# Two-layer trunk: gated linear attention, latent softmax attention and MLPs

A Trainium2 kernel in raw Bass, and a series of changes to it. Each change is traced through the code, then its result is given.

The kernel keeps activations feature-major in SBUF and forms its weight-unit products from split weights: the scalar engine writes `w_hi`, the vector engine writes the remainder `w_lo`, and `mm3` issues three matmuls. Weight units pass through two `stage` slots and four split slots, handed on by `stage_in`, `hi_ready`, `lo_ready` and `tile_done`. The first layer's linear attention walks the list `SLOTS`: each slot may project one tile, decay levels of one pack, run score groups, and issue the delayed `outputs`, `head_sum` and gating of earlier heads. Projections alternate between two PSUM banks, while `misc` is passed between users through the list `misc_read`. Every engine runs its own instruction stream, so all order across engines comes from semaphore counts.

## The inputs

The reference program's inputs, by name, type and shape:

~~~text
x: float32 [1, 512, 1024]
positions: int32 [1, 512]
norm_gains: float32 [2, 4, 1024]
ev_w_in: float32 [1, 1024, 3600]
hg_lb_table: float32 [2, 512]
gla_w_gate: float32 [1, 16, 256]
gla_b_gate: float32 [1, 256]
hg_out_norm: float32 [1, 128]
gla_out_norm: float32 [1, 128]
ev_w_out: float32 [1, 1024, 1024]
od_w_in: float32 [1, 1024, 704]
mla_q_norm: float32 [1, 384]
mla_w_uq: float32 [1, 384, 1536]
mla_kv_norm: float32 [1, 256]
mla_w_ukv: float32 [1, 256, 2048]
od_w_out: float32 [1, 1024, 1024]
mlp_w1: float32 [2, 1024, 4096]
mlp_w2: float32 [2, 4096, 1024]
~~~

## The kernel

This version passes the check below. Parts that the changes do not touch are left out, as marked.

~~~python
from contextlib import ExitStack
import concourse.bass as bass
from concourse import mybir
ALU = mybir.AluOpType
ACT = mybir.ActivationFunctionType
F32 = mybir.dt.float32
F32R = mybir.dt.float32r
I32 = mybir.dt.int32
AX_X = mybir.AxisListType.X
P = 128
T = 512
D = 1024
KD = D // P
NT = T // P
F = 4 * D
GROUPS = F // D
EPS = 1e-6
EXP_MAX = -87.0
HEADS = 4
GLA_DK = 64
GATE_RANK = 16
GATE_TEMP = 16.0
LEVELS = 7
PAIRS = 7
Q_RANK_T, KV_RANK_T = 3, 2
MLA_HEADS = 8
NOPE, ROPE, VDIM = 128, 64, 128
SCALE = float(NOPE + ROPE) ** -0.5
MASKED = -1e30
HQ, HF, HI, HG, GQ, GK, GV, GR, GA = 0, 512, 1024, 1536, 2048, 2304, 2560, 3072, 3584
V_LB, V_BG, V_HGN, V_GLN, V_QN, V_KVN, V_ROWS = 64, 72, 74, 75, 76, 79, 81
STAGE, SPLIT = 2, 4
UNIT = KD * P
TWO_PI_A, TWO_PI_B, TWO_PI_C = 6.28125, 0.0019350051879882812, 3.0199159819567e-07
MAGIC = 12582912.0
PI_IN = 3.1415925
def trunk(nc, x, positions, norm_gains, ev_w_in, hg_lb_table, gla_w_gate, gla_b_gate, hg_out_norm,
          gla_out_norm, ev_w_out, od_w_in, mla_q_norm, mla_w_uq, mla_kv_norm, mla_w_ukv, od_w_out,
          mlp_w1, mlp_w2, rope_const, out):
    PACKS = [("gla", 0), ("gla", 1), ("hg", 0), ("hg", 1), ("hg", 2), ("hg", 3)]
    HEAD = [4, 5, 6, 7, 0, 1, 2, 3]
    PACK_OF = [0, 0, 1, 1, 2, 3, 4, 5]
    FIRST = [0, 2, 4, 5, 6, 7]
    def gate_col(o):
        return GR + (HEAD[o] - 4) * P if HEAD[o] >= 4 else HG + HEAD[o] * P
    def key_tiles(p):
        kind, a = PACKS[p]
        if kind == "gla":
            return [(("k", p), GK + a * P), (("q", p), GQ + a * P), (("z", p), None)]
        return [(("f", p), HF + a * P), (("q", p), HQ + a * P)]
    def value_tiles(p):
        kind, a = PACKS[p]
        return [(("v", o), (GV + (HEAD[o] - 4) * P) if kind == "gla" else HI + a * P)
                for o in range(8) if PACK_OF[o] == p]
    GATES = [(), (), (0, 1), (2, 3), (4,), (5,), (6, 7), ()]
    SLOTS = []
    for st in range(8):
        values = value_tiles(st - 1) if 1 <= st < 7 else []
        turned = [(("w", o), None) for (_, o), _ in values]
        keys = key_tiles(st) if st < 6 else []
        gates = [(("g", o), gate_col(o)) for o in GATES[st]]
        todo = values + (keys or gates)[:1] + turned + (keys + gates)[1:]
        items = [(st - 1, lv) for lv in range(LEVELS + 2)] if 1 <= st < 7 else []
        groups = [(o, c) for o in range(8) if PACK_OF[o] == st - 2 for c in range(NT)] if st >= 2 else []
        todo = todo or [(None, None)] * NT
        long_ = [i for i, (tile, col) in enumerate(todo) if col is not None or tile is None]
        n = len(long_)
        for i, (tile, col) in enumerate(todo):
            a, b = (long_.index(i), long_.index(i) + 1) if i in long_ else (0, 0)
            SLOTS.append((tile, col, items[a * len(items) // n:b * len(items) // n],
                          groups[a * len(groups) // n:b * len(groups) // n],
                          st if i == len(todo) - 1 and st < 6 else None))
    SLOTS += [(None, None, [], [], None)] * 4
    OUTPUTS, SQUARES, SUMS, MIXES = [[[] for _ in SLOTS] for _ in range(4)]
    pending = []
    for i, (tile, col, _, groups, _) in enumerate(SLOTS):
        if col is not None or tile is None:
            OUTPUTS[i] = pending
            pending = groups
            for o, c in OUTPUTS[i]:
                if c == NT - 1:
                    SQUARES[i].append(o)
    square_slot = [i for i in range(len(SLOTS)) for _ in SQUARES[i]] + [len(SLOTS) - 2]
    for o in range(8):
        gap = min(square_slot[o + 1] - square_slot[o], 3)
        MIXES[square_slot[o] + gap].append(o)
        SUMS[square_slot[o] + gap - 1].append(o)
    def rows(w, c0, c1):
        return w[:, c0:c1].rearrange("(k p) c -> p k c", p=P)
    units = []
    tile_of_unit = []
    tile_no = {}
    unit_no = {}
    def add_tile(name, unit=None):
        tile_no[name] = len(tile_no)
        if unit is not None:
            tile_of_unit[unit] = tile_no[name]
    def add_unit(name, loads):
        unit_no[name] = len(units)
        units.append(loads)
        tile_of_unit.append(None)
        return unit_no[name]
# ... lines 103 to 112 left out
    def add_mlp(layer):
        for g in range(GROUPS):
            for m in range(2 * KD):
                add_tile(("mlp", layer, g, m), add_unit(("mlp", layer, g, m), None))
# ... lines 117 to 156 left out
    def unit_size(u):
        return UNIT if units[u] is None else units[u][0][0][0] * units[u][0][0][1]
    with ExitStack() as ctx:
        def sb(name, shape, dt=F32, scope=ctx):
            return scope.enter_context(nc.sbuf_tensor(name, shape, dt))
        def sem(name):
            return ctx.enter_context(nc.semaphore(name))
# ... lines 164 to 206 left out
        GATE_SLOTS = 6
# ... lines 208 to 221 left out
        bank = [ctx.enter_context(nc.psum_tensor(f"bank{b}", [P, T], F32)) for b in range(2)]
        pp = [ctx.enter_context(nc.psum_tensor(f"pp{b}", [P, 8, P], F32)) for b in range(2)]
        po = ctx.enter_context(nc.psum_tensor("po", [P, T], F32))
        misc = ctx.enter_context(nc.psum_tensor("misc", [P, T], F32))
# ... lines 226 to 264 left out
        def says(name, s, value):
            read[tile_no[name]] = (s, value)
# ... lines 267 to 287 left out
        def wait_read(eng, n):
            eng.wait_ge(*read[n])
        def wait_bank(eng, n, i=None):
            if i is None:
                if n >= 2:
                    wait_read(eng, n - 2)
            else:
                s, value = read[n - 2]
                eng.wait_ge(s, value + KD * (i - 1))
        def wait_tile(eng, n, i=0):
            eng.wait_ge(tile_done, n + 1 + 16 * i)
        def split_high(act, u, i=0):
            if u >= n_units:
                return
            act.wait_ge(stage_in[u % STAGE], loaded[u] + 16 * (16 // STAGE) * i)
            if u >= SPLIT:
                act.wait_ge(tile_done, tile_of_unit[u - SPLIT] + 1 + 16 * i)
            n = unit_size(u)
            nc.scalar.copy(w_hi[:, u % SPLIT, 0:n], stage[:, u % STAGE, 0:n]).then_inc(hi_ready, 1)
        def split_low(dve, u, i=0):
            if u >= n_units:
                return
            dve.wait_ge(hi_ready, u + 1 + 16 * i)
            n = unit_size(u)
            nc.vector.tensor_tensor(w_lo[:, u % SPLIT, 0:n], stage[:, u % STAGE, 0:n],
                                    w_hi[:, u % SPLIT, 0:n].bitcast(F32), ALU.subtract).then_inc(lo_ready, 1)
        AHEAD_HI, AHEAD_LO = SPLIT, SPLIT - 1
        class Chain:
            def __init__(self, eng, s):
                self.eng, self.sem, self.n = eng, s, 0
            def link(self, ins, i=0, per=0):
                self.n += 1
                ins.then_inc(self.sem, 1)
                self.eng.wait_ge(self.sem, self.n + per * i)
        def halves(ap, L):
            return ap.rearrange("p (b h j) -> p b h j", h=2, j=L)
        def gain(layer, n, k):
            c = (layer * 4 + n) * KD + k
            return vec[:, c:c + 1]
# ... lines 327 to 332 left out
            def stage_free(u, i=0):
                if u >= STAGE:
                    sp.wait_ge(hi_ready, u - STAGE + 1 + 16 * i)
                    sp.wait_ge(lo_ready, u - STAGE + 1 + 16 * i)
            def load(u):
                stage_free(u)
                for shape, c0, c1, src in units[u]:
                    size = shape[0] * shape[1]
                    slot = stage[:, u % STAGE, 0:size].rearrange("p (k c) -> p k c", k=shape[0])
                    if c0 is None:
                        dst = slot[:, c1, :].rearrange("p (h c) -> p h c", c=P)
                    else:
                        dst = slot[:, :, c0:c1]
                    sp.dma_start(dst, src).then_inc(stage_in[u % STAGE], 16)
# ... lines 347 to 373 left out
        def _(pool):
# ... lines 375 to 382 left out
            for lv in range(2, LEVELS):
                L = 64 >> lv
# ... lines 385 to 392 left out
            for p in range(len(PACKS)):
                pool.wait_ge(b_ready, p + 1)
                for lv in range(LEVELS + 1):
                    item = p * (LEVELS + 2) + lv
                    if item >= 3:
                        pool.wait_ge(xl_ready, item - 2)
                    L = 64 >> lv
                    if lv < LEVELS:
                        ref = halves(b_sb[:, :], L)[:, :, 0, L - 1:L]
                    else:
                        L = P // 2
# ... lines 404 to 416 left out
        def _(act):
            ch = Chain(act, act_chain)
            small = [(0, norm_gains.rearrange("l n (k p) -> (l n k) p", p=P)),
                     (V_LB, hg_lb_table.rearrange("r (h p) -> (r h) p", p=P)),
                     (V_BG, gla_b_gate.rearrange("e (k p) -> (e k) p", p=P)),
                     (V_HGN, hg_out_norm), (V_GLN, gla_out_norm),
                     (V_QN, mla_q_norm.rearrange("e (k p) -> (e k) p", p=P)),
                     (V_KVN, mla_kv_norm.rearrange("e (k p) -> (e k) p", p=P))]
            for r, src in small:
                act.dma_start(vrows[r:r + src.shape[0], :], src).then_inc(vec_in, 16)
            act.dma_start(w_gate[:, :], gla_w_gate[0]).then_inc(vec_in, 16)
            act.dma_start(ropec[:, :], rope_const).then_inc(vec_in, 16)
            def inv_rms(src, width, slot, ready):
                ch.link(nc.scalar.activation(rinv[:, slot, :], src, ACT.Ln, bias=eps[:, 0:1], scale=1.0 / width))
                nc.scalar.activation(rinv[:, slot, :], rinv[:, slot, :], ACT.Exp, scale=-0.5).then_inc(ready, 1)
            def pre_norm(j, xs, hs):
                for k in range(KD):
                    act.wait_ge(x_ready, xs + k + 1)
                    if k >= 2:
                        act.wait_ge(sq_used[j], k - 1)
                    nc.scalar.activation(sq[:, k % 2, :], xT[:, k, :], ACT.Square).then_inc(sq_ready[j], 1)
                act.wait_ge(sq_used[j], KD)
                inv_rms(misc[:, :], D, 0, r_ready[j])
                for k in range(KD):
                    act.wait_ge(h_f32, hs + k + 1)
                    nc.scalar.copy(h_hi[:, k, :], tmp[:, k % 2, :]).then_inc(h_high, 1)
            def y_square(j, ys, m):
                act.wait_ge(y_ready[j], ys + m + 1)
                if m >= 2:
                    act.wait_ge(sq_used[j], m - 1)
                nc.scalar.activation(sq[:, m % 2, :], y[:, m, :], ACT.Square).then_inc(sq_ready[j], 1)
            def post_norm(j):
                act.wait_ge(sq_used[j], KD)
                inv_rms(misc[:, :], D, 1, r_ready[j])
            def pump(u, i=0):
                split_high(act, u + AHEAD_HI, i)
            nc.scalar.preload_act_table_set("natural_log_exp_and_others")
            act.wait_ge(consts_ready, 4)
            act.wait_ge(vec_ready, 2)
            nc.scalar.activation(lbt[:, 1:3, :], lbt[:, 1:3, :], ACT.Exp).then_inc(vec_ready, 1)
            for u in range(AHEAD_HI):
                split_high(act, u)
            pre_norm(0, 0, 0)
            n = tile_no[("ga", 0)]
            wait_tile(act, n)
            nc.scalar.copy(ga_t[:, :], bank[n % 2][0:GATE_RANK, :]).then_inc(ga_ready, 1)
            pump(unit_no[("ga", 0)])
            def decay(p, lv):
                s = 1.0 if PACKS[p][0] == "hg" else 1.0 / GATE_TEMP
                item = p * (LEVELS + 2) + lv
                d = dec[:, item % 3, :]
                if lv <= LEVELS:
                    act.wait_ge(d_ready, p * (LEVELS + 1) + lv + 1)
                if lv < LEVELS:
                    v = halves(d, 64 >> lv)
                    nc.scalar.activation(v[:, :, 0, :], v[:, :, 0, :], ACT.Exp, scale=-s).then_inc(e_ready, 1)
                    nc.scalar.activation(v[:, :, 1, :], v[:, :, 1, :], ACT.Exp, scale=s).then_inc(e_ready, 1)
                elif lv == LEVELS:
                    nc.scalar.activation(d, d, ACT.Exp, scale=-s).then_inc(e_ready, 1)
                    if p >= 2:
                        act.wait_ge(state_ready, p - 1)
                    last = b_sb[:, :].rearrange("p (c j) -> p c j", j=P)[:, :, P - 1]
                    nc.scalar.activation(e_last[:, p % 2, :], last, ACT.Exp, scale=s).then_inc(e_ready, 1)
                else:
                    act.wait_ge(xl_ready, item - 2)
                    nc.scalar.activation(d, b_sb[:, :], ACT.Exp, scale=s).then_inc(e_ready, 1)
            def sigmoid(t, clamped, ready):
                act.wait_ge(*clamped)
                ch.link(nc.scalar.activation(t, t, ACT.Exp, scale=-1.0))
                ch.link(nc.scalar.activation(t, t, ACT.Ln, bias=1.0))
                nc.scalar.activation(t, t, ACT.Exp, scale=-1.0).then_inc(ready, 1)
            def evacuate(what, i):
                n = tile_no[(what, i)]
                ps = bank[n % 2][:, :]
                wait_tile(act, n)
                if what in ("q", "k") and i >= 3:
                    act.wait_ge(p_done, NT * FIRST[i - 2])
                if what == "f":
                    sigmoid(t_f[:, :], (f_clamped, i - 1), f_sig)
                elif what == "g":
                    sigmoid(t_g[:, :], (g_clamped, i + 1), g_sig)
                elif what == "q":
                    scale = 1.0 if PACKS[i][0] == "hg" else GLA_DK ** -0.5
                    nc.scalar.activation(qs[i % 3], ps, ACT.Copy, scale=scale).then_inc(q_ready, 1)
                    if PACKS[i][0] == "hg":
                        act.wait_ge(f_gate, i + 1)
                        nc.scalar.activation(t_f[:, :], t_f[:, :], ACT.Ln).then_inc(f_log, 1)
                elif what == "k":
                    nc.scalar.activation(ks[i % 3], ps, ACT.Copy).then_inc(k_ready, 1)
                elif what == "v":
                    if i >= 4:
                        act.wait_ge(o_done, i - 3)
                    nc.scalar.activation(vbuf[:, i % 4, :], ps, ACT.Copy).then_inc(v_raw, 1)
                elif what == "w":
                    nc.scalar.activation(vbuf[:, i % 4, :], ps, ACT.Copy).then_inc(v_ready, 1)
                elif what == "z":
                    if i >= 1:
                        act.wait_ge(b_ready, i)
                    bg = vec[:, V_BG + i:V_BG + i + 1]
                    nc.scalar.activation(t_f[:, :], ps, ACT.Identity, bias=bg).then_inc(z_read, 1)
                    act.wait_ge(z_read, i + 1)
                    ch.link(nc.scalar.activation(t_g[:, :], t_f[:, :], ACT.Abs))
                    ch.link(nc.scalar.activation(t_g[:, :], t_g[:, :], ACT.Exp, scale=-1.0))
                    nc.scalar.activation(t_g[:, :], t_g[:, :], ACT.Ln, bias=1.0).then_inc(f_log, 1)
            def head_square(o):
                act.wait_ge(o_done, o + 1)
                if o >= 1:
                    act.wait_ge(o_sum, o)
                    act.wait_ge(mix_ready, o)
                nc.scalar.activation(sq[:, 0, :], po[:, :], ACT.Square).then_inc(o_sq, 1)
                nc.scalar.activation(sq[:, 1, :], po[:, :], ACT.Copy).then_inc(o_read, 1)
            def head_norm(o):
                act.wait_ge(o_sum, o + 1)
                if o >= 1:
                    act.wait_ge(mix_f32, o)
                inv_rms(misc[:, :], P, 0, o_rinv)
            def head_high(o):
                act.wait_ge(mix_f32, o + 1)
                nc.scalar.copy(a_hi[:, HEAD[o], :], sq[:, 1, :]).then_inc(mix_high, 1)
# ... lines 536 to 554 left out
            def linear_out(name, j):
                for m in range(KD):
                    if m >= 1:
                        y_square(j, 0, m - 1)
                    wait_tile(act, tile_no[(name, m)])
                    pump(unit_no[(name, m)])
                y_square(j, 0, KD - 1)
                post_norm(j)
# ... lines 563 to 619 left out
            def q_evacuate(a):
                if a == 1:
                    act.wait_ge(rope_ready, 1)
                for hh in range(2):
                    n = tile_no[("qn", a, hh)]
                    wait_tile(act, n)
                    nc.scalar.activation(qn[:, a % 2, hh, :], bank[n % 2][:, :], ACT.Copy,
                                         scale=SCALE).then_inc(qn_ready, 1)
                pump(unit_no[("qn", a)])
                wait_tile(act, tile_no[("qr", a, 1)])
                pump(unit_no[("qr", a)])
            def att_out(h):
                act.wait_ge(pv_done, h + 1)
                nc.scalar.copy(a_hi[:, h, :], po[:, :]).then_inc(att_high, 1)
            q_evacuate(0)
            for j in range(4 * MLA_HEADS + 2):
                if j % 8 == 0 and j // 8 + 1 < MLA_HEADS // 2:
                    q_evacuate(j // 8 + 1)
                if j < 4 * MLA_HEADS:
                    width = (j % 4 + 1) * P
                    act.wait_ge(nmax_ready, j + 1)
                    nc.scalar.activation(prob[:, j % 3, 0:width], s_bank[j % 3][:, 0:width], ACT.Exp,
                                         bias=stat[:, 0, j:j + 1], accum_out=stat[:, 1, j:j + 1]).then_inc(prob_exp, 1)
                if j >= 6 and j % 4 == 2:
                    att_out(j // 4 - 1)
# ... lines 645 to 649 left out
        def _(dve):
            ch = Chain(dve, dve_chain)
            def pump(u, i=0):
                split_low(dve, u + AHEAD_LO, i)
            def pre_norm(j, layer, which, hs):
                dve.wait_ge(r_ready[j], 1)
                for k in range(KD + 1):
                    if 2 <= k < KD:
                        dve.wait_ge(h_ready, hs + k - 1)
                    if k < KD:
                        nc.vector.scalar_tensor_tensor(out=tmp[:, k % 2, :], in0=xT[:, k, :], scalar=gain(layer, which, k),
                                                       in1=rinv[:, 0, :], op0=ALU.mult, op1=ALU.mult).then_inc(h_f32, 1)
                    if k >= 1:
                        dve.wait_ge(h_high, hs + k)
                        nc.vector.tensor_tensor(h_lo[:, k - 1, :], tmp[:, (k - 1) % 2, :],
                                                h_hi[:, k - 1, :].bitcast(F32), ALU.subtract).then_inc(h_ready, 1)
                dve.wait_ge(h_ready, hs + KD)
            def post_norm(j, layer, which):
                dve.wait_ge(r_ready[j], 1)
                for k in range(KD):
                    ch.link(nc.vector.scalar_tensor_tensor(out=y[:, k, :], in0=y[:, k, :], scalar=gain(layer, which, k),
                                                           in1=rinv[:, 1, :], op0=ALU.mult, op1=ALU.mult))
                    nc.vector.tensor_tensor(xT[:, k, :], xT[:, k, :], y[:, k, :], ALU.add).then_inc(x_ready, 1)
# ... lines 673 to 675 left out
            t0, t1 = vec[:, V_LB:V_LB + HEADS], vec[:, V_LB + HEADS:V_LB + 2 * HEADS]
            ch.link(nc.vector.tensor_tensor(lbt[:, 0, :], t0, t1, ALU.max))
            ch.link(nc.vector.tensor_tensor(lbt[:, 1, :], t0, lbt[:, 0, :], ALU.subtract))
            nc.vector.tensor_tensor(lbt[:, 2, :], t1, lbt[:, 0, :], ALU.subtract).then_inc(vec_ready, 1)
            dve.wait_ge(vec_ready, 3)
            ch.link(nc.vector.tensor_tensor(lbt[:, 0, :], lbt[:, 1, :], lbt[:, 2, :], ALU.add))
            ch.link(nc.vector.reciprocal(lbt[:, 3, :], lbt[:, 0, :]))
            ch.link(nc.vector.tensor_tensor(lbt[:, 4, :], lbt[:, 1, :], lbt[:, 3, :], ALU.mult))
            ch.link(nc.vector.tensor_scalar(lbt[:, 5, :], lbt[:, 4, :], -1.0, 1.0, ALU.mult, ALU.add))
            for b in range(2):
                nc.vector.memset(pp[b][:, 0, :], 0.0).then_inc(p_zero, 1)
            for k in range(KD):
                n = tile_no[("x", k)]
                wait_tile(dve, n)
                nc.vector.tensor_copy(xT[:, k, :], bank[n % 2][:, :]).then_inc(x_ready, 1)
            for u in range(AHEAD_LO):
                split_low(dve, u)
            pre_norm(0, 0, 0, 0)
            wait_tile(dve, tile_no[("ga", 0)])
            pump(unit_no[("ga", 0)])
            def decayed(p, lv):
                item = p * (LEVELS + 2) + lv
                q, k, e, x_ = qs[p % 3], ks[p % 3], dec[:, item % 3, :], xls[p % 2]
                done = p * (2 * LEVELS + 3) + 2 * lv
                dve.wait_ge(e_ready, done + 2 if lv <= LEVELS else done + 1)
                if lv < LEVELS:
                    L = 64 >> lv
                    nc.vector.tensor_tensor(halves(x_[:, lv, :], L)[:, :, 0, :], halves(k, L)[:, :, 0, :],
                                            halves(e, L)[:, :, 0, :], ALU.mult)
                    nc.vector.tensor_tensor(halves(x_[:, lv, :], L)[:, :, 1, :], halves(q, L)[:, :, 1, :],
                                            halves(e, L)[:, :, 1, :], ALU.mult).then_inc(xl_ready, 1)
                elif lv == LEVELS:
                    if p >= 1:
                        dve.wait_ge(ket_done, p)
                    nc.vector.tensor_tensor(ke[:, :], k, e, ALU.mult).then_inc(xl_ready, 1)
                else:
                    if p >= 2:
                        dve.wait_ge(o_done, FIRST[p - 1])
                    nc.vector.tensor_tensor(qes[p % 2], q, e, ALU.mult).then_inc(xl_ready, 1)
            def clamp(what, i):
                n = tile_no[(what, i)]
                wait_tile(dve, n)
                if what == "f":
                    dve.wait_ge(b_ready, i)
                    nc.vector.tensor_scalar(t_f[:, :], bank[n % 2][:, :], EXP_MAX, None, ALU.max).then_inc(f_clamped, 1)
                else:
                    dve.wait_ge(f_gate, 2)
                    if i >= 1:
                        dve.wait_ge(gate_ready, i)
                    nc.vector.tensor_scalar(t_g[:, :], bank[n % 2][:, :], EXP_MAX, None, ALU.max).then_inc(g_clamped, 1)
            def evacuate(what, i):
                n = tile_no[(what, i)]
                if what == "f":
                    a = PACKS[i][1]
                    dve.wait_ge(f_sig, i - 1)
                    ch.link(nc.vector.tensor_scalar(t_f[:, :], t_f[:, :], lbt[:, 5, a:a + 1], lbt[:, 4, a:a + 1],
                                                    ALU.mult, ALU.add))
                    nc.vector.tensor_scalar(ks[i % 3], t_f[:, :], -1.0, 1.0, ALU.mult, ALU.add).then_inc(f_gate, 1)
                elif what == "g":
                    dve.wait_ge(g_sig, i + 1)
                    if i >= GATE_SLOTS:
                        dve.wait_ge(mix_f32, i - GATE_SLOTS + 1)
                    nc.vector.tensor_tensor(y[:, i % GATE_SLOTS, :], bank[n % 2][:, :], t_g[:, :],
                                            ALU.mult).then_inc(gate_ready, 1)
                elif what == "z":
                    dve.wait_ge(f_log, i + 1)
                    nc.vector.scalar_tensor_tensor(out=t_f[:, :], in0=t_f[:, :], scalar=0.0, in1=t_g[:, :],
                                                   op0=ALU.min, op1=ALU.subtract).then_inc(f_gate, 1)
                else:
                    wait_tile(dve, n)
            def cumulate(p):
                dve.wait_ge(f_log, p + 1)
                dve.wait_ge(f_gate, p + 1)
                for c in range(NT):
                    s = slice(c * P, (c + 1) * P)
                    ins = nc.vector.tensor_tensor_scan(b_sb[:, s], ones[:, :], t_f[:, s], 0.0, ALU.mult, ALU.add)
                ins.then_inc(b_ready, 1)
            def head_gate(o):
                dve.wait_ge(o_rinv, o + 1)
                g = V_HGN if HEAD[o] < 4 else V_GLN
                ch.link(nc.vector.scalar_tensor_tensor(out=sq[:, 1, :], in0=sq[:, 1, :], scalar=vec[:, g:g + 1],
                                                       in1=rinv[:, 0, :], op0=ALU.mult, op1=ALU.mult))
                dve.wait_ge(gate_ready, o + 1)
                nc.vector.tensor_tensor(sq[:, 1, :], sq[:, 1, :], y[:, o % GATE_SLOTS, :], ALU.mult).then_inc(mix_f32, 1)
            def head_low(o):
                dve.wait_ge(mix_high, o + 1)
                nc.vector.tensor_tensor(a_lo[:, HEAD[o], :], sq[:, 1, :], a_hi[:, HEAD[o], :].bitcast(F32),
                                        ALU.subtract).then_inc(mix_ready, 1)
            def update_state(p):
                dve.wait_ge(kv_done, p + 1)
                kv = misc[:, 0:(NT - 1) * P].rearrange("p (c d) -> p c d", c=NT - 1)
                ch.link(nc.vector.tensor_copy(state[:, 0, :], kv[:, 0, :]))
                for cc in range(1, NT - 1):
                    ins = nc.vector.scalar_tensor_tensor(
                        out=state[:, cc, :], in0=state[:, cc - 1, :], scalar=e_last[:, p % 2, cc:cc + 1],
                        in1=kv[:, cc, :], op0=ALU.mult, op1=ALU.add)
                    if cc < NT - 2:
                        ch.link(ins)
                ins.then_inc(state_ready, 1)
            def group(o, c):
                idx = o * NT + c
                pm = tmp[:, :, :].rearrange("p a t -> p (a t)")[:, 0:PAIRS * P]
                dve.wait_ge(p_done, idx + 1)
                if idx >= 1:
                    dve.wait_ge(a_ready, idx)
                nc.vector.tensor_tensor(pm, pp[idx % 2][:, 0:PAIRS, :].rearrange("p l t -> p (l t)"),
                                        masks[:, :, :].rearrange("p l t -> p (l t)"), ALU.mult).then_inc(p_read, 1)
                dve.wait_ge(p_read, idx + 1)
                nc.vector.tensor_reduce(a_sb[:, idx % 4, :], pm.rearrange("p (l t) -> p t l", l=PAIRS),
                                        AX_X, ALU.add).then_inc(a_ready, 1)
                if c == 1 and FIRST[PACK_OF[o]] == o:
                    update_state(PACK_OF[o])
            for i, (tile, col, items, groups, end) in enumerate(SLOTS):
                if tile is not None:
                    if tile[0] in "fg":
                        clamp(*tile)
                    if col is not None:
                        wait_tile(dve, tile_no[tile])
                        pump(unit_no[tile])
                    evacuate(*tile)
                for o in MIXES[i]:
                    head_gate(o)
                for p, lv in items:
                    decayed(p, lv)
                if end is not None:
                    cumulate(end)
                for o in MIXES[i]:
                    head_low(o)
                for o, c in groups:
                    group(o, c)
            def linear_out(name, j):
                for m in range(KD):
                    n = tile_no[(name, m)]
                    wait_tile(dve, n)
                    nc.vector.tensor_copy(y[:, m, :], bank[n % 2][:, :]).then_inc(y_ready[j], 1)
                    pump(unit_no[(name, m)])
                    if name == "eo":
                        n = tile_no[("x2", m)]
                        wait_tile(dve, n)
                        nc.vector.tensor_copy(xT[:, m, :], bank[n % 2][:, :]).then_inc(x2_ready, 1)
# ... lines 816 to 870 left out
            def latents():
                order = ((3, V_KVN, 1), (4, V_KVN + 1, 1), (0, V_QN, 0), (1, V_QN + 1, 0), (2, V_QN + 2, 0))
                for j in range(6):
# ... lines 874 to 880 left out
                    if j >= 1:
                        k = order[j - 1][0]
                        dve.wait_ge(h_high, 3 * KD + j)
                        nc.vector.tensor_tensor(h_lo[:, k, :], tmp[:, (j - 1) % 2, :], h_hi[:, k, :].bitcast(F32),
                                                ALU.subtract).then_inc(h_ready, 1)
            def rotate(n_plain, n_swapped, scale, dst, ready, done):
                wait_tile(dve, n_plain)
                nc.vector.scalar_tensor_tensor(out=dst, in0=bank[n_plain % 2][:, :], scalar=scale, in1=cosd[:, :],
                                               op0=ALU.mult, op1=ALU.mult).then_inc(rot_read, 1)
                wait_tile(dve, n_swapped)
                if done:
                    dve.wait_ge(ready, done)
                nc.vector.scalar_tensor_tensor(out=ang[:, :], in0=bank[n_swapped % 2][:, :], scalar=scale, in1=sind[:, :],
                                               op0=ALU.mult, op1=ALU.mult).then_inc(rot_read, 1)
                wait_read(dve, n_swapped)
                nc.vector.tensor_tensor(dst, dst, ang[:, :], ALU.add).then_inc(ready, 1)
            for m in (5, 6):
                n = tile_no[("oi", m)]
# ... lines 899 to 911 left out
            def q_evacuate(a):
                wait_tile(dve, tile_no[("qn", a, 1)])
                pump(unit_no[("qn", a)])
                rotate(tile_no[("qr", a, 0)], tile_no[("qr", a, 1)], SCALE, qr[:, a % 2, :], qr_ready, a)
                pump(unit_no[("qr", a)])
            def att_out(h):
                dve.wait_ge(att_high, h + 1)
                nc.vector.tensor_tensor(a_lo[:, h, :], po[:, :], a_hi[:, h, :].bitcast(F32),
                                        ALU.subtract).then_inc(att_ready, 1)
            dve.wait_ge(rope_ready, 1)
            q_evacuate(0)
            for j in range(4 * MLA_HEADS + 2):
                if j % 8 == 0 and j // 8 + 1 < MLA_HEADS // 2:
                    q_evacuate(j // 8 + 1)
                if j < 4 * MLA_HEADS:
                    width = (j % 4 + 1) * P
                    dve.wait_ge(s_done, j + 1)
                    nc.vector.tensor_reduce(stat[:, 0, j:j + 1], s_bank[j % 3][:, 0:width], AX_X, ALU.max,
                                            negate=True).then_inc(nmax_ready, 1)
                if 1 <= j <= 4 * MLA_HEADS:
                    i = j - 1
# ... lines 933 to 956 left out
        def _(pe):
            def mm3(dst, wh, wl, xh, xl_, first, last):
                nc.tensor.matmul(dst, wh, xl_, start=first, stop=False)
                nc.tensor.matmul(dst, wl, xh, start=False, stop=False)
                return nc.tensor.matmul(dst, wh, xh, start=False, stop=last)
            def slot(u, cols):
                n = unit_size(u)
                return (w_hi[:, u % SPLIT, 0:n].rearrange("p (k c) -> p k c", c=cols),
                        w_lo[:, u % SPLIT, 0:n].rearrange("p (k c) -> p k c", c=cols))
            def feature_tile(u, n, src_hi, src_lo, ready=None, base=0, i=None, kt=KD, k0=0, cols=P, c0=0, width=P, order=None):
                wh, wl = slot(u, cols)
                pe.wait_ge(lo_ready, u + 1 + (0 if i is None else 16 * (i - 1)))
                wait_bank(pe, n, i)
                for j, k in enumerate(order or range(kt)):
                    if ready is not None:
                        pe.wait_ge(ready, base + j + 1)
                    c = slice(c0, c0 + width)
                    ins = mm3(bank[n % 2][0:width, :], wh[:, k, c], wl[:, k, c], src_hi[:, k0 + k, :],
                              src_lo[:, k0 + k, :], j == 0, j == kt - 1)
                ins.then_inc(tile_done, 1)
            def sum_squares(j, k, total=KD, dst=misc, first=None, last=None):
                pe.wait_ge(sq_ready[j], k + 1)
                nc.tensor.matmul(dst[:, :], ones[:, :], sq[:, k % 2, :], start=(k == 0 if first is None else first),
                                 stop=(k == total - 1 if last is None else last)).then_inc(sq_used[j], 1)
            def norm_sums(j):
                for k in range(KD):
                    sum_squares(j, k)
# ... lines 984 to 997 left out
            def project(tile, col):
                n = tile_no[tile]
                what, i = tile
                if what == "z":
                    pe.wait_ge(ga_ready, 1)
                    wait_bank(pe, n)
                    nc.tensor.matmul(bank[n % 2][:, :], w_gate[:, i * P:(i + 1) * P], ga_t[:, :], start=True,
                                     stop=True).then_inc(tile_done, 1)
                    return
                if what == "w":
# ... lines 1008 to 1015 left out
            def head_rows(o):
                w_ = P if HEAD[o] < 4 else GLA_DK
                first = (o - FIRST[PACK_OF[o]]) * w_
                return slice(first, first + w_)
            def pairs(o, c):
                p, idx, r, s = PACK_OF[o], o * NT + c, head_rows(o), slice(c * P, (c + 1) * P)
                pe.wait_ge(xl_ready, (p + 1) * (LEVELS + 2))
                if idx >= 2:
                    pe.wait_ge(p_read, idx - 1)
                else:
                    pe.wait_ge(p_zero, idx + 1)
                for lv in range(2):
                    L = 64 >> lv
                    for b in range(0, P, 2 * L):
                        nc.tensor.matmul(pp[idx % 2][b:b + L, 0, b + L:b + 2 * L], xls[p % 2][r, lv, c * P + b:c * P + b + L],
                                         xls[p % 2][r, lv, c * P + b + L:c * P + b + 2 * L], start=True, stop=True)
                for lv in range(2, LEVELS):
                    nc.tensor.matmul(pp[idx % 2][:, lv - 1, :], xls[p % 2][r, lv, s], xls[p % 2][r, lv, s],
                                     start=True, stop=True)
                nc.tensor.matmul(pp[idx % 2][:, PAIRS - 1, :], ks[p % 3][r, s], qs[p % 3][r, s], start=True,
                                 stop=True).then_inc(p_done, 1)
            def outputs(o, c):
                p, idx, r, s = PACK_OF[o], o * NT + c, head_rows(o), slice(c * P, (c + 1) * P)
# ... lines 1039 to 1050 left out
            def head_sum(o):
                pe.wait_ge(o_sq, o + 1)
                pe.wait_ge(*misc_read[-1])
                misc_read.append((o_rinv, o + 1))
                nc.tensor.matmul(misc[:, :], ones[:, :], sq[:, 0, :], start=True, stop=True).then_inc(o_sum, 1)
            def transpose_keys(p):
                pe.wait_ge(xl_ready, (p + 1) * (LEVELS + 2))
                if misc_read:
                    pe.wait_ge(*misc_read[-1])
                misc_read.append((ket_ready, p + 1))
                for c in range(NT - 1):
                    ins = nc.tensor.transpose(misc[:, c * P:(c + 1) * P], ke[:, c * P:(c + 1) * P], ident[:, :])
                ins.then_inc(ket_done, 1)
            def chunk_states(p):
                heads = [o for o in range(8) if PACK_OF[o] == p]
                pe.wait_ge(ket_ready, p + 1)
                pe.wait_ge(v_ready, heads[-1] + 1)
                pe.wait_ge(*misc_read[-1])
                misc_read.append((state_ready, p + 1))
                for c in range(NT - 1):
                    s = slice(c * P, (c + 1) * P)
                    for o in heads:
                        r = head_rows(o)
                        ins = nc.tensor.matmul(misc[r, s], ke_t[:, c, r], vbuf[:, o % 4, s], start=True, stop=True)
                ins.then_inc(kv_done, 1)
            for i, (tile, col, items, groups, end) in enumerate(SLOTS):
                if tile is not None:
                    project(tile, col)
                for o, c in OUTPUTS[i]:
                    outputs(o, c)
                for o in SUMS[i]:
                    head_sum(o)
                for o, c in groups:
                    first = FIRST[PACK_OF[o]] == o
                    if c == 0 and first:
                        transpose_keys(PACK_OF[o])
                    pairs(o, c)
                    if c == 1 and first:
                        chunk_states(PACK_OF[o])
            def linear_out(name, j, ready):
                for m in range(KD):
                    feature_tile(unit_no[(name, m)], tile_no[(name, m)], a_hi, a_lo, ready if m == 0 else None,
                                 order=HEAD if name == "eo" else None)
                    if m >= 1:
                        sum_squares(j, m - 1)
                    if name == "eo":
                        n = tile_no[("x2", m)]
                        pe.wait_ge(x_again, 16)
                        wait_bank(pe, n)
                        for t in range(NT):
                            ins = nc.tensor.transpose(bank[n % 2][:, t * P:(t + 1) * P],
                                                      x_tok[:, t, m * P:(m + 1) * P], ident[:, :])
                        ins.then_inc(tile_done, 1)
                sum_squares(j, KD - 1)
            def mlp(layer, j, hs):
                n0, u0 = tile_no[("mlp", layer, 0, 0)], unit_no[("mlp", layer, 0, 0)]
                def group(g, i=None, last=False):
                    n, u = n0 + 2 * KD * g, u0 + 2 * KD * g
                    for m in range(KD):
                        feature_tile(u + m, n + m, h_hi, h_lo, h_ready if g == 0 and m == 0 else None, hs, i)
                    for m in range(KD, 2 * KD):
                        ready = hid_ready[layer] if m == KD else None
                        feature_tile(u + m, n + m, a_hi, a_lo, ready, KD * (g if i is None else i), i)
                        if last and m > KD:
                            sum_squares(j, m - KD - 1)
                group(0)
# ... lines 1117 to 1150 left out
            def project_q(a):
                for what in ("qn", "qr"):
                    for hh in range(2):
                        feature_tile(unit_no[(what, a)], tile_no[(what, a, hh)], h_hi, h_lo,
                                     h_ready if a == 0 else None, 3 * KD + 2, kt=Q_RANK_T, cols=2 * P, c0=hh * P)
            def scores(j):
# ... lines 1157 to 1169 left out
                nc.tensor.matmul(dst[:, width - P:width], mask_q[:, :], mask_k[:, :], start=False,
                                 stop=True).then_inc(s_done, 1)
            def transposes(j):
                pe.wait_ge(prob_ready, j + 1)
                if j >= 2:
                    pe.wait_ge(pt_ready, j - 1)
                for kb in range(j % 4 + 1):
                    ins = nc.tensor.transpose(t_bank[j % 2][:, kb, :], prob[:, j % 3, kb * P:(kb + 1) * P], ident[:, :])
                ins.then_inc(pt_done, 1)
            def values(h):
                pe.wait_ge(pt_ready, 4 * h + 4)
                if h >= 1:
                    pe.wait_ge(att_ready, h)
                for kb in range(NT):
                    ins = nc.tensor.matmul(po[:, kb * P:T], v_tok[:, kb, h * P:(h + 1) * P], p_t[:, kb, kb * P:T],
                                           start=(kb == 0), stop=(kb == NT - 1))
                ins.then_inc(pv_done, 1)
# ... lines 1187 to 1213 left out
_INS = ["x", "positions", "norm_gains", "ev_w_in", "hg_lb_table", "gla_w_gate", "gla_b_gate", "hg_out_norm",
        "gla_out_norm", "ev_w_out", "od_w_in", "mla_q_norm", "mla_w_uq", "mla_kv_norm", "mla_w_ukv", "od_w_out",
        "mlp_w1", "mlp_w2"]
def kernel(**inputs):
# ... lines 1218 to 1222 left out
    rope_const = np.stack([np.tile(inv_freq, 4), np.tile(sign, 2)], axis=1).astype(np.float32)
# ... lines 1224 to 1226 left out
    args = [nc.dram_tensor(n, a.shape, mybir.dt.from_np(a.dtype), kind="ExternalInput").ap() for n, a in arrays.items()]
    out = nc.dram_tensor("out_0", (1, T, D), F32, kind="ExternalOutput").ap()
# ... lines 1229 to 1232 left out
~~~

## The check

Each version is built for the chip and then run in the instruction-level simulator with its race detector on. The run must end, and the outputs must be finite and agree with the reference within bounds. A version can fail by a data race (a PSUM bank conflict among them), a semaphore race, a deadlock, NaN or inf, wrong values, a read of memory that it has not written, or a refusal by the build. The simulator fills memory that was never written with NaN and refuses most reads of bytes that still belong to an earlier tile.

## Change 1, to the kernel above

~~~diff
--- before.py
+++ after.py
@@ -52,17 +52,19 @@
         kind, a = PACKS[p]
         return [(("v", o), (GV + (HEAD[o] - 4) * P) if kind == "gla" else HI + a * P)
                 for o in range(8) if PACK_OF[o] == p]
-    GATES = [(), (), (0, 1), (2, 3), (4,), (5,), (6, 7), ()]
+    GATES = [(), (), (0, 1), (2,), (3,), (4,), (5,), (6, 7)]
     SLOTS = []
     for st in range(8):
         values = value_tiles(st - 1) if 1 <= st < 7 else []
         turned = [(("w", o), None) for (_, o), _ in values]
         keys = key_tiles(st) if st < 6 else []
         gates = [(("g", o), gate_col(o)) for o in GATES[st]]
-        todo = values + (keys or gates)[:1] + turned + (keys + gates)[1:]
+        first = (keys or gates)[:1]
+        todo = values + first + turned + [t for t in gates + keys if t not in first]
         items = [(st - 1, lv) for lv in range(LEVELS + 2)] if 1 <= st < 7 else []
         groups = [(o, c) for o in range(8) if PACK_OF[o] == st - 2 for c in range(NT)] if st >= 2 else []
-        todo = todo or [(None, None)] * NT
+        if st == 7:
+            todo += [(None, None)] * 2
         long_ = [i for i, (tile, col) in enumerate(todo) if col is not None or tile is None]
         n = len(long_)
         for i, (tile, col) in enumerate(todo):
~~~

The change moves several gate tiles to later stages, places a stage's gates ahead of its remaining key tiles, and gives the last stage two empty slots after its gates. Two things are to be checked: whether every `head_gate(o)` reaches its `gate_ready` wait only after the vector engine has evacuated gate `o`, and whether `t_f` stays intact from the "f" tile to `cumulate` with gates in between.

In the vector engine's loop a slot runs `clamp` and `evacuate` for its tile before `for o in MIXES[i]`, and only this engine's `evacuate` raises `gate_ready`. The stages now start at slots 0, 3, 10, 18, 23, 28, 33 and 36, which puts gates 0 to 7 in slots 15, 16, 21, 26, 31, 34, 36 and 37. The heads' last `outputs` fall in slots 15, 18, 21, 23, 28, 33, 36 and 40, with 42 as the closing entry. The gaps are 3, 3, 2, 3, 3, 3, 3, 2, so `head_gate` stands in 18, 21, 23, 26, 31, 36, 39 and 42. Heads 3 and 4 share a slot with their gate, and there `evacuate` comes first.

A gate tile touches `t_g`, its bank and `y`, never `t_f`. For pack 2, `f_gate` reaches 3 in slot 12, the logarithm under "q" waits for that 3, and `cumulate(2)` in slot 17 waits for `f_log` 3 and `f_gate` 3. The next "f" tile's `clamp` waits `b_ready` 3, so `t_f` stays whole until `cumulate` has read it.

Verdict: it passes the check.

Result: the version passed the check.

## Change 2, on top of change 1

~~~diff
--- before.py
+++ after.py
@@ -52,7 +52,7 @@
         kind, a = PACKS[p]
         return [(("v", o), (GV + (HEAD[o] - 4) * P) if kind == "gla" else HI + a * P)
                 for o in range(8) if PACK_OF[o] == p]
-    GATES = [(), (), (0, 1), (2,), (3,), (4,), (5,), (6, 7)]
+    GATES = [(), (), (0, 1), (2, 3), (), (4,), (5,), (6, 7)]
     SLOTS = []
     for st in range(8):
         values = value_tiles(st - 1) if 1 <= st < 7 else []
@@ -431,17 +431,24 @@
             def inv_rms(src, width, slot, ready):
                 ch.link(nc.scalar.activation(rinv[:, slot, :], src, ACT.Ln, bias=eps[:, 0:1], scale=1.0 / width))
                 nc.scalar.activation(rinv[:, slot, :], rinv[:, slot, :], ACT.Exp, scale=-0.5).then_inc(ready, 1)
-            def pre_norm(j, xs, hs):
+            def pre_norm(j, xs, hs, split_first=False):
                 for k in range(KD):
                     act.wait_ge(x_ready, xs + k + 1)
                     if k >= 2:
                         act.wait_ge(sq_used[j], k - 1)
                     nc.scalar.activation(sq[:, k % 2, :], xT[:, k, :], ACT.Square).then_inc(sq_ready[j], 1)
+                    if split_first and k == KD // 2:
+                        split_high(act, 0)
                 act.wait_ge(sq_used[j], KD)
                 inv_rms(misc[:, :], D, 0, r_ready[j])
+                if split_first:
+                    split_high(act, 1)
+                    split_high(act, 2)
                 for k in range(KD):
                     act.wait_ge(h_f32, hs + k + 1)
                     nc.scalar.copy(h_hi[:, k, :], tmp[:, k % 2, :]).then_inc(h_high, 1)
+                if split_first:
+                    split_high(act, 3)
             def y_square(j, ys, m):
                 act.wait_ge(y_ready[j], ys + m + 1)
                 if m >= 2:
@@ -456,9 +463,7 @@
             act.wait_ge(consts_ready, 4)
             act.wait_ge(vec_ready, 2)
             nc.scalar.activation(lbt[:, 1:3, :], lbt[:, 1:3, :], ACT.Exp).then_inc(vec_ready, 1)
-            for u in range(AHEAD_HI):
-                split_high(act, u)
-            pre_norm(0, 0, 0)
+            pre_norm(0, 0, 0, split_first=True)
             n = tile_no[("ga", 0)]
             wait_tile(act, n)
             nc.scalar.copy(ga_t[:, :], bank[n % 2][0:GATE_RANK, :]).then_inc(ga_ready, 1)
@@ -690,9 +695,10 @@
                 n = tile_no[("x", k)]
                 wait_tile(dve, n)
                 nc.vector.tensor_copy(xT[:, k, :], bank[n % 2][:, :]).then_inc(x_ready, 1)
-            for u in range(AHEAD_LO):
-                split_low(dve, u)
+            split_low(dve, 0)
+            split_low(dve, 1)
             pre_norm(0, 0, 0, 0)
+            split_low(dve, 2)
             wait_tile(dve, tile_no[("ga", 0)])
             pump(unit_no[("ga", 0)])
             def decayed(p, lv):
~~~

The change moves gate 3 a stage earlier and spreads the first four `split_high` calls and first three `split_low` calls around the first `pre_norm`. Two things are to be checked: whether the start-up waits on `hi_ready`, `lo_ready`, `stage_in` and `sq_used` form no cycle, and whether each `gate_ready` count is reached before the `head_gate` that needs it under the new `GATES`.

`stage_free` lets units 0 and 1 load at once; unit 2 needs one `hi_ready` and one `lo_ready`, unit 3 needs two of each. `split_high(act, 0)` follows the fifth square, which needs `x_ready` 5 and `sq_used` 3. All eight `xT` copies precede `split_low(dve, 0)`, and `sum_squares` waits only on `sq_ready`. So both counts reach 1 and unit 2 loads. `inv_rms` needs `sq_used` 8; after it come units 1 and 2, and `split_low(dve, 1)` makes `lo_ready` 2, which admits unit 3's load. The vector engine then enters `pre_norm`, the scalar engine makes its `h_hi` copies, and `split_high(act, 3)` finds its load already allowed. `split_low(dve, 2)` asks for `hi_ready` 3, raised before those copies. Each wait points at earlier work, so there is no cycle.

Gates 0 to 7 are evacuated in slots 15, 16, 21, 22, 31, 34, 36 and 37. `MIXES` places their heads in 18, 21, 24, 27, 31, 36, 39 and 42. The only tie is slot 31, where `evacuate` precedes `head_gate`, so every count is reached in time.

Verdict: it passes the check.

Result: the version passed the check.

## Change 3, on top of change 2

~~~diff
--- before.py
+++ after.py
@@ -72,13 +72,13 @@
             SLOTS.append((tile, col, items[a * len(items) // n:b * len(items) // n],
                           groups[a * len(groups) // n:b * len(groups) // n],
                           st if i == len(todo) - 1 and st < 6 else None))
-    SLOTS += [(None, None, [], [], None)] * 4
+    SLOTS += [(None, None, [], [], None)] * 5
     OUTPUTS, SQUARES, SUMS, MIXES = [[[] for _ in SLOTS] for _ in range(4)]
-    pending = []
+    pending = [[], []]
     for i, (tile, col, _, groups, _) in enumerate(SLOTS):
         if col is not None or tile is None:
-            OUTPUTS[i] = pending
-            pending = groups
+            OUTPUTS[i] = pending[0]
+            pending = [pending[1], groups]
             for o, c in OUTPUTS[i]:
                 if c == NT - 1:
                     SQUARES[i].append(o)
@@ -791,7 +791,7 @@
                 dve.wait_ge(p_read, idx + 1)
                 nc.vector.tensor_reduce(a_sb[:, idx % 4, :], pm.rearrange("p (l t) -> p t l", l=PAIRS),
                                         AX_X, ALU.add).then_inc(a_ready, 1)
-                if c == 1 and FIRST[PACK_OF[o]] == o:
+                if c == 2 and FIRST[PACK_OF[o]] == o:
                     update_state(PACK_OF[o])
             for i, (tile, col, items, groups, end) in enumerate(SLOTS):
                 if tile is not None:
@@ -1093,7 +1093,7 @@
                     if c == 0 and first:
                         transpose_keys(PACK_OF[o])
                     pairs(o, c)
-                    if c == 1 and first:
+                    if c == 2 and first:
                         chunk_states(PACK_OF[o])
             def linear_out(name, j, ready):
                 for m in range(KD):
~~~

The change issues each group's `outputs` two long slots later instead of one, adds a trailing slot, and moves `chunk_states` and `update_state` to `c == 2`. Two things are to be checked: whether `a_sb[:, idx % 4, :]` is read by `outputs` before the group four later overwrites it, and whether `state` is replaced only after the previous pack's last `outputs` and before its own pack's first use.

`group` writes `a_sb[:, idx % 4, :]` after `p_done` reaches idx + 1, an increment carried by the last matmul of `pairs`. No long slot holds more than two groups, so group idx + 4 lies at least two long slots after idx. `outputs` for idx is issued exactly two long slots after its group, and within a slot `OUTPUTS[i]` goes ahead of `groups`. It therefore precedes `pairs` for idx + 4, and matmuls complete in program order (the Trainium skill, "TensorE: Matmul & The Clock Gate"). The buffer is read before it is rewritten.

`update_state(p)` waits for `kv_done` p + 1, raised by the last matmul of `chunk_states(p)`. For packs 1 to 5 that call is in slots 19, 27, 31, 34 and 38; the previous pack's last `outputs` are in 19, 25, 29, 34 and 37, and come first where the slot is shared. State entry 0 covers chunk 0, so chunk 1 is the first that can need one: its `outputs` stand in 22, 28, 32, 36 and 39, behind each `chunk_states`. For pack 0 the pair is slots 12 and 15.

Verdict: it passes the check.

Result: the version passed the check.

## Change 4, on top of change 2

~~~diff
--- before.py
+++ after.py
@@ -463,7 +463,9 @@
             act.wait_ge(consts_ready, 4)
             act.wait_ge(vec_ready, 2)
             nc.scalar.activation(lbt[:, 1:3, :], lbt[:, 1:3, :], ACT.Exp).then_inc(vec_ready, 1)
-            pre_norm(0, 0, 0, split_first=True)
+            for u in range(AHEAD_HI):
+                split_high(act, u)
+            pre_norm(0, 0, 0)
             n = tile_no[("ga", 0)]
             wait_tile(act, n)
             nc.scalar.copy(ga_t[:, :], bank[n % 2][0:GATE_RANK, :]).then_inc(ga_ready, 1)
@@ -487,11 +489,6 @@
                 else:
                     act.wait_ge(xl_ready, item - 2)
                     nc.scalar.activation(d, b_sb[:, :], ACT.Exp, scale=s).then_inc(e_ready, 1)
-            def sigmoid(t, clamped, ready):
-                act.wait_ge(*clamped)
-                ch.link(nc.scalar.activation(t, t, ACT.Exp, scale=-1.0))
-                ch.link(nc.scalar.activation(t, t, ACT.Ln, bias=1.0))
-                nc.scalar.activation(t, t, ACT.Exp, scale=-1.0).then_inc(ready, 1)
             def evacuate(what, i):
                 n = tile_no[(what, i)]
                 ps = bank[n % 2][:, :]
@@ -499,9 +496,13 @@
                 if what in ("q", "k") and i >= 3:
                     act.wait_ge(p_done, NT * FIRST[i - 2])
                 if what == "f":
-                    sigmoid(t_f[:, :], (f_clamped, i - 1), f_sig)
+                    act.wait_ge(b_ready, i)
+                    nc.scalar.activation(t_f[:, :], ps, ACT.Exp, scale=-1.0).then_inc(f_sig, 1)
                 elif what == "g":
-                    sigmoid(t_g[:, :], (g_clamped, i + 1), g_sig)
+                    act.wait_ge(f_gate, 2)
+                    if i >= 1:
+                        act.wait_ge(gate_ready, i)
+                    nc.scalar.activation(t_g[:, :], ps, ACT.Exp, scale=-1.0).then_inc(g_sig, 1)
                 elif what == "q":
                     scale = 1.0 if PACKS[i][0] == "hg" else GLA_DK ** -0.5
                     nc.scalar.activation(qs[i % 3], ps, ACT.Copy, scale=scale).then_inc(q_ready, 1)
~~~

The change restores the four up-front `split_high` calls and replaces the scalar engine's `sigmoid` on "f" and "g" tiles with one `Exp` read directly from the bank. Two things are to be checked: whether the scalar engine's writes to `t_f` and `t_g` are ordered against those in `clamp`, and whether both buffers hold the sigmoid the vector engine expects when `f_sig` and `g_sig` rise.

The vector engine's `clamp` is unchanged: for an "f" tile it runs `wait_tile(dve, n)`, then `dve.wait_ge(b_ready, i)`, then reads `bank[n % 2][:, :]` and writes `t_f`. The scalar engine now runs `wait_tile(act, n)`, `act.wait_ge(b_ready, i)` and an `Exp` that reads `ps`, the same bank and all 128 partitions, into `t_f`. The removed `sigmoid` held the scalar engine's wait on `f_clamped`. At the first "f" tile, i = 2 in slot 12, both engines are released by the same tile and the same `b_ready` 2, and nothing orders their reads. The Trainium skill, "PSUM — Partial Sum Buffer", counts ScalarE read against VectorE read on one bank and quadrant as a collision that corrupts data on a chip.

The second place is faulty too. Both engines write `t_f` unordered, and the scalar engine stores exp(-x), while `evacuate` multiplies `t_f` as a finished sigmoid; `t_g` is treated alike. The bank clash is met first, because both instructions read the bank before they have a result to store, and no gate tile precedes slot 12.

Verdict: it fails with a data race.

Result: the version failed with a data race.

~~~text
PsumBankConflict: PSUM bank conflict (core 0): DVE READ(bank1) and the earlier Activation READ(bank1) both use PSUM bank 1, partitions 0-31, and nothing orders them: the earlier instruction is Activation instruction #85 and engine DVE is only synchronized with Activation instructions through #84. Two engines may not access one 2048-byte PSUM bank within the same 32-partition quadrant at the same time, reads included and whether or not their bytes overlap (here partitions 0-127 on Activation and 0-127 on DVE): the bank is one single-ported RAM per partition and the hardware does not arbitrate. On trn2 the NEFF runs to completion and NRT reports TRAINIUM_NC_ERROR_TYPE_PSUM_COLLISION (NRT_EXEC_COMPLETED_WITH_ERR, code 1004), a colliding read can return corrupted data and a colliding Activation or DVE write is mostly dropped; measured for every pairing of a PE write, an Activation read or write and a DVE read or write in one block, clean across quadrants and across banks. Order the two with a semaphore wait, or put them on different banks. (neuron-cc's scheduler fences such pairs, in a pass concourse does not run; Tile serializes the accesses to each PSUM bank.)
[cut]
~~~

## Change 5, on top of change 1

~~~diff
--- before.py
+++ after.py
@@ -52,7 +52,7 @@
         kind, a = PACKS[p]
         return [(("v", o), (GV + (HEAD[o] - 4) * P) if kind == "gla" else HI + a * P)
                 for o in range(8) if PACK_OF[o] == p]
-    GATES = [(), (), (0, 1), (2,), (3,), (4,), (5,), (6, 7)]
+    GATES = [(), (), (0, 1), (2, 3), (), (4,), (5,), (6, 7)]
     SLOTS = []
     for st in range(8):
         values = value_tiles(st - 1) if 1 <= st < 7 else []
@@ -72,13 +72,13 @@
             SLOTS.append((tile, col, items[a * len(items) // n:b * len(items) // n],
                           groups[a * len(groups) // n:b * len(groups) // n],
                           st if i == len(todo) - 1 and st < 6 else None))
-    SLOTS += [(None, None, [], [], None)] * 4
+    SLOTS += [(None, None, [], [], None)] * 5
     OUTPUTS, SQUARES, SUMS, MIXES = [[[] for _ in SLOTS] for _ in range(4)]
-    pending = []
+    pending = [[], []]
     for i, (tile, col, _, groups, _) in enumerate(SLOTS):
         if col is not None or tile is None:
-            OUTPUTS[i] = pending
-            pending = groups
+            OUTPUTS[i] = pending[0]
+            pending = [pending[1], groups]
             for o, c in OUTPUTS[i]:
                 if c == NT - 1:
                     SQUARES[i].append(o)
@@ -431,7 +431,7 @@
             def inv_rms(src, width, slot, ready):
                 ch.link(nc.scalar.activation(rinv[:, slot, :], src, ACT.Ln, bias=eps[:, 0:1], scale=1.0 / width))
                 nc.scalar.activation(rinv[:, slot, :], rinv[:, slot, :], ACT.Exp, scale=-0.5).then_inc(ready, 1)
-            def pre_norm(j, xs, hs):
+            def pre_norm(j, xs, hs, split_first=False):
                 for k in range(KD):
                     act.wait_ge(x_ready, xs + k + 1)
                     if k >= 2:
@@ -690,9 +690,10 @@
                 n = tile_no[("x", k)]
                 wait_tile(dve, n)
                 nc.vector.tensor_copy(xT[:, k, :], bank[n % 2][:, :]).then_inc(x_ready, 1)
-            for u in range(AHEAD_LO):
-                split_low(dve, u)
+            split_low(dve, 0)
+            split_low(dve, 1)
             pre_norm(0, 0, 0, 0)
+            split_low(dve, 2)
             wait_tile(dve, tile_no[("ga", 0)])
             pump(unit_no[("ga", 0)])
             def decayed(p, lv):
@@ -785,7 +786,7 @@
                 dve.wait_ge(p_read, idx + 1)
                 nc.vector.tensor_reduce(a_sb[:, idx % 4, :], pm.rearrange("p (l t) -> p t l", l=PAIRS),
                                         AX_X, ALU.add).then_inc(a_ready, 1)
-                if c == 1 and FIRST[PACK_OF[o]] == o:
+                if c == 2 and FIRST[PACK_OF[o]] == o:
                     update_state(PACK_OF[o])
             for i, (tile, col, items, groups, end) in enumerate(SLOTS):
                 if tile is not None:
@@ -1087,7 +1088,7 @@
                     if c == 0 and first:
                         transpose_keys(PACK_OF[o])
                     pairs(o, c)
-                    if c == 1 and first:
+                    if c == 2 and first:
                         chunk_states(PACK_OF[o])
             def linear_out(name, j, ready):
                 for m in range(KD):
~~~

The change moves gate 3 earlier, delays `outputs` to two long slots, moves `chunk_states` and `update_state` to `c == 2`, defers `split_low(dve, 2)`, and adds an unused `split_first` parameter. Two things are to be checked: whether the four up-front `split_high` calls can finish with only two `lo_ready` increments before `pre_norm`, and whether `state` and `a_sb` outlive their delayed `outputs` readers.

The scalar engine still calls `split_high` for units 0 to 3 before `pre_norm(0, 0, 0)`. Units 0 and 1 need no `stage_free` wait, so `hi_ready` reaches 2. The vector engine's `xT` copies wait for tensor-engine tiles and stand behind `vec_ready` 3, raised ahead of the splits; then `split_low(dve, 0)` and `split_low(dve, 1)` need 1 and 2 and make `lo_ready` 2. Unit 3's load asks for exactly 2 of each, so all four splits finish. `split_low(dve, 2)` later finds `hi_ready` 3 and gives the `lo_ready` 3 that unit 4's load needs. `split_first` is read nowhere.

No long slot holds more than two groups; head 6, for one, has two in slot 33 and two in 34. `outputs` for (6, 0) is in slot 36, ahead of `pairs(7, 0)`, whose `p_done` admits the rewrite of that `a_sb` place; matmuls complete in program order (the Trainium skill, "TensorE: Matmul & The Clock Gate"). `chunk_states` for packs 1 to 5 stands in 19, 27, 31, 34 and 38, and the previous pack's last `outputs` in 19, 25, 29, 34 and 37, first where shared. `update_state` waits for its `kv_done`, so `state` outlives those readers.

Verdict: it passes the check.

Result: the version passed the check.
